# Transformer block with SSM, sparse attention, PEER experts, convolution mixer, MLP

A Trainium2 kernel in Tile, and a series of changes to it. Each change is traced through the code, then its result is given.

The kernel runs one block over 256 tokens, keeping the features in the two `xs` tiles. Weights come in halves by sync DMA into `"raw"` tiles, are split by ScalarE and VectorE into high and low F32R parts (`"wh"`, `"wl"`), and are multiplied by three TensorE products into one of three `"mm"` banks. In the expert phase, up tiles fill activation buffers from `free` while `pump` feeds selection pieces and gate steps from `todo` between them; the gates pass through `gdr`, `weigh` scales a group, and `down` accumulates it. Semaphores and slot waits come from the framework's dependency tracking, each tag having a fixed number of slots. `issue_after` places the VectorE work that `pump` takes from `todo` behind the newest weight split, and `load_behind` places the loads of `ada_tile` behind the newest weight load.

## The inputs

The reference program's inputs, by name, type and shape:

~~~text
x: float32 [1, 256, 2048]
c: float32 [1, 2048]
w_ada: float32 [1, 2048, 12288]
b_ada: float32 [1, 12288]
norm1_g: float32 [1, 2048]
norm2_g: float32 [1, 2048]
w_in: float32 [1, 2048, 3608]
w_out: float32 [1, 2048, 2048]
beta_ssm: float32 [1, 1024]
beta_attn: float32 [1, 1024]
ssm_lam_re: float32 [1, 64, 64]
ssm_lam_im: float32 [1, 64, 64]
ssm_log_dt: float32 [1, 64]
ssm_b_re: float32 [1, 64, 64, 16]
ssm_b_im: float32 [1, 64, 64, 16]
ssm_c_re: float32 [1, 64, 16, 64]
ssm_c_im: float32 [1, 64, 16, 64]
ssm_d: float32 [1, 64, 16]
ssm_w_glu: float32 [1, 1024, 1024]
ssm_b_glu: float32 [1, 1024]
cmp_pe_k: float32 [1, 32, 128]
cmp_w1_k: float32 [1, 4096, 256]
cmp_w2_k: float32 [1, 256, 128]
cmp_pe_v: float32 [1, 32, 128]
cmp_w1_v: float32 [1, 4096, 256]
cmp_w2_v: float32 [1, 256, 128]
rel_bias: float32 [32, 8]
peer_w_q: float32 [1, 2048, 2048]
peer_k1: float32 [1, 128, 128]
peer_k2: float32 [1, 128, 128]
peer_u: float32 [1, 16384, 2048]
peer_v: float32 [1, 16384, 2048]
final_g: float32 [2048]
g_mix_2: float32 [1, 2048]
w_in_2: float32 [1, 2048, 4352]
w_gate_2: float32 [1, 2048, 6144]
b_gate_2: float32 [1, 6144]
b_glu_2: float32 [1, 1536]
w_dw_a_2: float32 [1, 31, 768]
b_dw_a_2: float32 [1, 768]
ln_g_a_2: float32 [1, 768]
ln_b_a_2: float32 [1, 768]
w_a_out_2: float32 [1, 768, 2048]
w_pool_grp_2: float32 [1, 4, 128, 128]
pool_scale_2: float32 [1, 512]
w_b_out_2: float32 [1, 512, 2048]
w_dw_c_2: float32 [1, 3, 768]
w_c_out_2: float32 [1, 768, 2048]
w_o_2: float32 [1, 2048, 2048]
g_mlp_2: float32 [1, 2048]
w_up_2: float32 [1, 2048, 8192]
w_down_2: float32 [1, 8192, 2048]
g_final_2: float32 [2048]
~~~

## The kernel

This version passes the check below. Parts that the changes do not touch are left out, as marked.

~~~python
from collections import deque
from contextlib import ExitStack
import concourse.bass as bass
from concourse import mybir
F32 = mybir.dt.float32
F32R = mybir.dt.float32r
BF16 = mybir.dt.bfloat16
I32 = mybir.dt.int32
U32 = mybir.dt.uint32
AF = mybir.ActivationFunctionType
OP = mybir.AluOpType
AX = mybir.AxisListType
PSUM = bass.MemoryType.PSUM
DRAM = bass.MemoryType.DRAM
L = 256
D = 2048
KD = 16
EPS = 1e-6
NEG = -1e30
LOG2E = 1.4426950408889634
LN2_HI = 0.693359375
LN2_LO = -2.12194440e-4
MAGIC = 12582912.0
GE = 8
AHEAD = 7
PE_ADA = [4, 5, 6, 7, 0, 1, 2, 3, 8, 9, 10, 11]
DVE_ADA = list(range(48, 96))
NRAW, NW, NADR, NGT = 4, 3, 2, 18
GATE_COST, LEAD = 1.8, 2
SLOW = ([1] * 9, [0] * 4, [0] * 6 + [1] * 2, [2] * 4, [1] * 16)
PEER_PUMP, MIX_PUMP = (2.6, 2.6, 3.5), (1.8, 1.8, 2.0, 1.8)
VEC = {}
_at = 0
for _name, _n in (
    ("b_ada", 96), ("norm1", 16), ("norm2", 16), ("beta", 16), ("b_glu", 8), ("final", 16),
    ("g_mix", 16), ("b_gate", 48), ("b_glu2", 12), ("w_dw_a", 186), ("b_dw_a", 6), ("ln_g", 6),
    ("ln_b", 6), ("pool_scale", 4), ("w_dw_c", 18), ("g_mlp", 16), ("g_final", 16),
    ("pe_k", 32), ("pe_v", 32), ("ssm_d", 32),
):
    VEC[_name] = (_at, _n)
    _at += _n
NVEC = _at
CON = {}
_at = 0
for _name, _n in (
    ("ident", 128), ("iota", 128), ("valid", 30), ("decay", 64), ("invcnt", 64), ("rows32", 32),
    ("spread", 128), ("shift", 512), ("flip", 128), ("onehot", 384), ("fan", 256),
):
    CON[_name] = (_at, _n)
    _at += _n
NCON, NCON2 = CON["spread"][0], CON["flip"][0]
def program(tc, I, out):
    nc = tc.nc
    V, S, G, T = nc.vector, nc.scalar, nc.gpsimd, nc.tensor
    with ExitStack() as top:
        body(top, tc, nc, V, S, G, T, I, out)
def body(top, tc, nc, V, S, G, T, I, out):
    def pool(name, space=None, stack=top):
        kw = {} if space is None else {"space": space}
        if space != DRAM:
            kw["reuse_waits"] = "tile"
        return stack.enter_context(tc.tile_pool(name=name, bufs=1, **kw))
    cp = pool("cp")
    wp = pool("wp")
    hp = pool("hp")
    start_stack = ExitStack()
    banks = [start_stack.enter_context(tc.tile_pool(name="ps0", bufs=1, space=PSUM, reuse_waits="tile"))]
    dr = pool("dr", DRAM)
    uid = [0]
    def tl(p, shape, dt=F32, tag=None, bufs=1):
        uid[0] += 1
        return p.tile(shape, dt, name=f"{tag}_{uid[0]}", tag=tag, bufs=bufs)
    def mm_bank():
        return tl(banks[0], [128, 512], F32, "mm", 3)
    def aux_bank():
        return tl(banks[0], [128, 512], F32, "aux", 3 if len(banks) > 1 else 2)
    def acc_bank():
        return tl(banks[0], [128, 512], F32, "acc", 2)
    par = tl(cp, [128, 3, 32], F32, "par")
    nc.sync.dma_start(par, I["ssm_par"])
    con = tl(cp, [128, NCON], F32, "con")
    nc.sync.dma_start(con, I["con"][:, :NCON])
    vec = tl(cp, [128, NVEC], F32, "vec")
    nc.sync.dma_start(vec, I["vec"])
    def C(name):
        a, n = CON[name]
        return con[:, a:a + n]
    def VC(name):
        a, n = VEC[name]
        return vec[:, a:a + n]
# ... lines 91 to 97 left out
    def pump(us=2.8, nslow=1):
        if fill:
            fill.popleft()()
        purse[0] = min(purse[0] + us, 6.0)
        while todo and purse[0] > 0:
            cost, fn = todo.popleft()
            with tc.issue_after(last_split[0]):
                fn()
            purse[0] -= cost
        for _ in range(nslow):
            if slow:
                slow.popleft()()
    def flush(queue):
        while queue:
            fn = queue.popleft()
            (fn[1] if queue is todo else fn)()
    last_load, last_split = [None], [None]
    def ins_of(i):
        return getattr(i, "ins", i)
    def load_behind(dst, src):
        if last_load[0] is None:
            nc.sync.dma_start(dst, src)
        else:
            with tc.issue_after(ins_of(last_load[0])):
                nc.sync.dma_start(dst, src)
    def load_half(src):
        r = tl(wp, [128, 1024], F32, "raw", NRAW)
        last_load[0] = nc.sync.dma_start(r, src)
        wh = tl(wp, [128, 1024], F32R, "wh", NW)
        wl = tl(wp, [128, 1024], F32R, "wl", NW)
        S.activation(wh, r, AF.Copy)
        last_split[0] = ins_of(V.tensor_tensor(wl, r, wh.bitcast(F32), op=OP.subtract))
        return wh, wl
    def load_w(src):
        return [load_half(src[:, i * 1024:(i + 1) * 1024]) for i in range(2)]
    adp = [None]
    def big_raw():
        return tl(adp[0][0], [128, 2048], F32, "adr", adp[0][1])
    def block(halves, b):
        wh, wl = halves[b // 8]
        o = (b % 8) * 128
        return wh[:, o:o + 128], wl[:, o:o + 128]
    def mm3(p, w, x, st, sp):
        T.matmul(p, w[0], x[0], start=st, stop=False)
        T.matmul(p, w[0], x[1], start=False, stop=False)
        T.matmul(p, w[1], x[0], start=False, stop=sp)
    class Pair:
        def __init__(self, p, n, tag, bufs):
            self.h = [tl(p, [128, 8, L], F32R, tag, bufs) for _ in range((n + 7) // 8)]
            self.l = [tl(p, [128, 8, L], F32R, tag, bufs) for _ in range((n + 7) // 8)]
        def __getitem__(self, k):
            return self.h[k // 8][:, k % 8], self.l[k // 8][:, k % 8]
    def split(dst, src, eng=None):
        S.activation(dst[0], src, AF.Copy)
        V.tensor_tensor(dst[1], src, dst[0].bitcast(F32), op=OP.subtract)
    def gemm_tile(halves, blocks, x, ks=None):
        p = mm_bank()[:, :L]
        ks = list(range(len(blocks))) if ks is None else ks
        for i, (b, k) in enumerate(zip(blocks, ks)):
            mm3(p, block(halves, b), x[k], i == 0, i == len(blocks) - 1)
        return p
    def row_sum(acc):
        p = aux_bank()[:, :L]
        T.matmul(p, ones, acc, start=True, stop=True)
        return p
    def token_sum(acc):
        p = aux_bank()[:, :2]
        for i in range(2):
            T.matmul(p[:, i:i + 1], acc[:, 128 * i:128 * i + 128], ones[:, 0:1], start=True, stop=True)
        return p
    def small():
        return tl(cp, [128, 2], F32, "nsm", 12)
    def rsqrt_tok(m):
        y, t = small(), small()
        S.activation(y, m, AF.Sqrt)
        V.reciprocal(y, y)
        V.tensor_tensor(t, y, y, op=OP.mult)
        V.tensor_tensor(t, t, m, op=OP.mult)
        V.tensor_scalar(t, t, -0.5, 1.5, op0=OP.mult, op1=OP.add)
        V.tensor_tensor(y, y, t, op=OP.mult)
        return y
    def rstd_tok(p, n):
        m = small()
        V.tensor_scalar(m, p, 1.0 / n, EPS, op0=OP.mult, op1=OP.add)
        return rsqrt_tok(m)
    def spread_tok(y, turned=False):
        dg = tl(cp, [128, 2, 128], F32, "diag", 1)
        V.tensor_tensor(dg, ident.unsqueeze(1).to_broadcast([128, 2, 128]), y.unsqueeze(2).to_broadcast([128, 2, 128]),
                        op=OP.mult)
        p = aux_bank()[:, :L]
        T.matmul(p.rearrange("p (c j) -> p j c", j=4) if turned else p, ones, dg.rearrange("p i t -> p (i t)"),
                 start=True, stop=True)
        r = tl(cp, [128, L], F32, "nrm", 3)
        S.activation(r, p, AF.Copy)
        return r
    def rstd_of(acc, n, turned=False):
        return spread_tok(rstd_tok(token_sum(acc), n), turned)
    class SumSq:
        def __init__(self, scp):
            self.acc = tl(scp, [128, L], F32, "ssq", 2)
            self.scp = scp
            self.n = 0
        def add(self, src, scale=1.0, eng=V):
            if self.n == 0:
                S.activation(self.acc, src, AF.Square, scale=scale)
            else:
                t = tl(self.scp, [128, L], F32, "sqt", 2)
                S.activation(t, src, AF.Square, scale=scale)
                eng.tensor_tensor(self.acc, self.acc, t, op=OP.add)
            self.n += 1
    def scaled_pair(dst, src, gain, rstd, shift, scp):
        t = tl(scp, [128, L], F32, "hft", 2)
        V.scalar_tensor_tensor(t, src, gain, rstd, op0=OP.mult, op1=OP.mult)
        S.activation(dst[0], t, AF.Identity, bias=shift)
        V.scalar_tensor_tensor(dst[1], t, shift, dst[0].bitcast(F32), op0=OP.add, op1=OP.subtract)
    def gained(dst, src, gain):
        S.activation(dst[0], src, AF.Copy, scale=gain)
        V.scalar_tensor_tensor(dst[1], src, gain, dst[0].bitcast(F32), op0=OP.mult, op1=OP.subtract)
# ... lines 216 to 219 left out
    norm = cp
    def xtile():
        return tl(cp, [128, 8, L], F32, "b8", 3)
    craw = tl(cp, [128, 16], F32, "craw")
    nc.sync.dma_start(craw, I["c_fm"])
    csig = tl(cp, [128, 16], F32, "csig")
    S.activation(csig, craw, AF.Sigmoid)
# ... lines 227 to 231 left out
    def early_raw():
        n = turn[0] = turn[0] + 1
        if n % 4 == 3:
            return [xtile().rearrange("p a b -> p (a b)")]
        if n % 4 == 0:
            return [tl(kp, [128, 1024], F32, "t4", 2) for _ in range(2)]
        return [big_raw()]
# ... lines 239 to 259 left out
    def ada_block(b, early=True):
        for fn in ada_parts(b, early):
            fn()
    def cb_make():
        cb = xtile().rearrange("p a b -> p (a b)")
        nc.sync.dma_start(cb, I["c"].to_broadcast([128, D]))
        sg = big_raw()
        S.activation(sg, cb, AF.Sigmoid)
        V.tensor_tensor(cb, cb, sg, op=OP.mult)
        return cb
    def ada_tile(j):
        raw = big_raw()
        load_behind(raw, I["w_ada_dve"][DVE_ADA.index(j)])
        V.scalar_tensor_tensor(raw, raw, 1.0, cb, op0=OP.mult, op1=OP.mult, accum_out=ada[:, j:j + 1])
# ... lines 274 to 323 left out
    def smx(n, dt=F32):
        return tl(sp_, [128, n], dt, f"sm{n}", {32: 24, 64: 8, 96: 16}[n])
    def sm():
        return smx(32)
    lr, li, ld = par[:, 0], par[:, 1], par[:, 2]
    def tt(o, a, b, op):
        V.tensor_tensor(o, a, b, op=op)
        return o
    def expo(x, n_=32):
        def sm(dt=F32):
            return smx(n_, dt)
        t = sm()
# ... lines 336 to 351 left out
    def sincos(x, n_):
        def sm(dt=F32):
            return smx(n_, dt)
        n = sm()
# ... lines 356 to 396 left out
    def cmul(ore, oim, are, aim, bre, bim, t1, t2, minus=None, eng=V):
        eng.tensor_tensor(t1, are, bre, op=OP.mult)
        eng.tensor_tensor(t2, aim, bim, op=OP.mult)
        eng.tensor_tensor(ore, t1, t2, op=OP.subtract)
        eng.tensor_tensor(t1, are if minus is None else minus, bim, op=OP.mult)
        eng.tensor_tensor(t2, aim, bre, op=OP.mult)
        eng.tensor_tensor(oim, t1, t2, op=OP.add if minus is None else OP.subtract)
    def ssm_params():
# ... lines 405 to 446 left out
        for lev in range(2):
            P_ = ph[:, lev]
# ... lines 449 to 492 left out
        def a_(r):
            return apow[:, r, :, q0:q0 + 4].rearrange("p k i -> p i k").unsqueeze(3).to_broadcast([128, 4, 5, 16])
        def c_(r):
            return cst[:, r].unsqueeze(2).to_broadcast([128, 4, 5, 16])
# ... lines 497 to 499 left out
        def w_(r):
            return wt[:, 3, r, q0:q0 + 4].unsqueeze(2).to_broadcast([128, 4, 16])
# ... lines 502 to 509 left out
    FULL = list(range(16))
# ... lines 511 to 514 left out
    def t1k():
        return tl(sp_, [128, L], F32, "t1", 9)
    def by_row(d, q):
        return d[q].rearrange("j h i c -> (h i) j c")
    def ssm_store_u(t, p):
        u = t1k().rearrange("p (j c) -> p j c", j=4)
        S.activation(u, p.rearrange("p (c j) -> p j c", j=4), AF.Copy)
        for q in range(2):
            nc.scalar.dma_start(by_row(udr[t], q), u[64 * q:64 * q + 64])
        nc.gpsimd.dma_start(bias[:, t], udr[t].rearrange("q j h i c -> (q j h) (i c)"))
# ... lines 525 to 553 left out
        def ph_(lev, r):
            p = ph[:, lev, r, q0:q0 + 4]
            return (p.unsqueeze(2) if lev == 0 else p.unsqueeze(3)).to_broadcast([128, 4, 8, 8])
        def v8(x):
            return x.rearrange("p (i a b) -> p i a b", i=4, a=8)
# ... lines 559 to 575 left out
        def c63(x):
            return x.rearrange("p (i c) -> p i c", i=4)[:, :, 0:63]
# ... lines 578 to 651 left out
    def compress(s):
        got = {}
        def part(c):
# ... lines 655 to 688 left out
            else:
                q = aux_bank()[:, :256].rearrange("p (g d) -> p g d", g=2)
                for g in range(2):
                    for m in range(2):
# ... lines 693 to 696 left out
    gate = tl(ap_, [128, 2, 32], F32, "gate")
    p = aux_bank()[:, :64].rearrange("p (i g) -> p i g", i=2)
    for i in range(2):
        T.transpose(p[:, i], gsig[:, i * 128:(i + 1) * 128], ident[:32, :32])
    V.tensor_copy(gate, p)
    def relative():
        rb = tl(ap_, [33, 8], F32, "rb")
        V.memset(rb, NEG)
        nc.sync.dma_start(rb[0:32], I["rel_bias"])
        p = aux_bank()[:8, :384]
        T.matmul(p, rb, con2[:33, 128:512], start=True, stop=True)
        rv = tl(ap_, [8, 384], F32, "rv")
        V.tensor_copy(rv, p)
        rdr = tl(dr, [8, 384], F32, "rdr")
        nc.sync.dma_start(rdr, rv)
        for hh in range(8):
            hk = tl(ap_, [128, L], F32, "t1", 8)
            nc.sync.dma_start(hk, bass.AP(tensor=rdr.tensor, offset=rdr.offset + hh * 384, ap=[[1, 128], [1, L]]))
            p = aux_bank()[:, :L]
            T.matmul(p, con2[:, 0:128], hk, start=True, stop=True)
            S.activation(bias[:, hh], p, AF.Copy)
    vsw = tl(ap_, [128, 2, 512], F32, "vsw")
    for f in range(4):
        vt = tl(ap_, [128, L], F32, "t1", 8)
        S.activation(vt, gemm_tile(load_w(win[17 + f]), FULL, h1), AF.Copy)
        p = aux_bank()[:, :L].rearrange("p (i d) -> p i d", i=2)
        for i in range(2):
            T.transpose(p[:, i], vt[:, 128 * i:128 * i + 128], ident)
# ... lines 725 to 731 left out
    def q_tile(f):
        qy[f] = tl(ap_, [128, L], F32, "qy", 11)
        S.activation(qy[f], gemm_tile(load_w(win[9 + f]), FULL, h1), AF.Copy, scale=128.0 ** -0.5)
        pump(0, SLOW[2][f])
    def compressed(g):
        p2 = aux_bank()[:, :256].rearrange("p (i t) -> p i t", i=2)
        for i in range(2):
            nk = 7 if i == 0 else 15
            p = aux_bank()[:, :64].rearrange("p (h n) -> p h n", h=4)
            for hd in range(4):
                T.matmul(p[:, hd, :15], qy[4 * g + hd][:, i * 128:(i + 1) * 128], kc[:, g, 0:15], start=True, stop=True)
# ... lines 743 to 762 left out
    def attend_a(hd):
        soft[hd] = []
        for i in range(2):
            n = 128 * (i + 1)
            p = aux_bank()[:, :2 * n].rearrange("p (b s) -> p b s", b=2)
            T.matmul(p, qy[hd][:, i * 128:(i + 1) * 128], ksw[:, hd // 4, :, :n], start=True, stop=True)
            lg = tl(ap_, [128, 2, n], F32, f"lg{i}", 3)
# ... lines 770 to 778 left out
            for b in range(2):
                S.activation(lg[:, b], lg[:, b], AF.Copy, scale=sm2[:, b:b + 1])
            soft[hd].append(lg)
    def attend_b(hd):
        g = hd // 4
        pts = []
        for i, lg in enumerate(soft.pop(hd)):
            pt = aux_bank()[:, :256 * (i + 1)].rearrange("p (b s t) -> p b s t", b=2, t=128)
            for b in range(2):
                for s in range(i + 1):
                    T.transpose(pt[:, b, s], lg[:, b, s * 128:(s + 1) * 128], ident)
            pts_ = tl(ap_, [128, 2, i + 1, 128], F32, f"pts{i}", 2)
            S.activation(pts_, pt, AF.Copy)
            pts.append(pts_)
        po = acc_bank()[:, :L]
        r = 32 * (hd % 4)
        T.matmul(po, vc[r:r + 32, g], ptc[r:r + 32, g], start=True, stop=False)
        for i in range(2):
            for b in range(2):
                for s in range(i + 1):
                    T.matmul(po[:, i * 128:(i + 1) * 128], vsw[:, s, b * 256 + g * 128:b * 256 + g * 128 + 128],
                             pts[i][:, b, s], start=False, stop=(i == 1 and b == 1 and s == 1))
        ss_a.add(po)
        mixed[8 + hd] = tl(ap_, [128, L], F32R, "qy", 11), ql[hd // 4][:, hd % 4]
        gained(mixed[8 + hd], po, VC("beta")[:, 8 + hd:9 + hd])
    q_tile(0)
    q_tile(1)
# ... lines 806 to 815 left out
    compressed(1)
    zp = Pair(hp, 8, "hp", 4)
    for t in range(8):
        split(zp[t], z8[:, t])
    ss_s = SumSq(norm)
    zm = Pair(hp, 8, "hp", 4)
    for c in range(4):
        hv = load_w(I["w_glu"][c])
        for f in range(2):
# ... lines 825 to 828 left out
            o = tl(ap_, [128, L], F32, "t1", 8)
            V.tensor_tensor(o, z8[:, t], sg, op=OP.mult)
            ss_s.add(o)
            mixed[t] = zm[t]
            gained([v.rearrange("p (c j) -> p j c", j=4) for v in zm[t]], o.rearrange("p (j c) -> p j c", j=4),
                   VC("beta")[:, t:t + 1])
        if c == 0:
# ... lines 836 to 844 left out
    V.tensor_tensor(g1, ada[:, 32:48], VC("b_ada")[:, 32:48], op=OP.add)
    xs = [xtile() for _ in range(2)]
    for i in range(2):
        nc.sync.dma_start(xs[i], I["x"][:, i * 8:(i + 1) * 8, :])
    ss2 = SumSq(norm)
    def out_tile(d):
        hv = load_w(I["w_out"][d])
        p = mm_bank().rearrange("p (s t) -> p s t", s=2)
        for s in (1, 0):
            for k in range(8 * s, 8 * s + 8):
                mm3(p[:, s], block(hv, k), mixed[k], k == 8 * s, k == 8 * s + 7)
        return p
    ahead = deque([out_tile(0)])
    rs = [None, rstd_of(ss_a.acc, 1024)]
    for d in range(16):
        if d < 15:
            ahead.append(out_tile(d + 1))
        if d == 0:
            rs[0] = rstd_of(ss_s.acc, 1024, True)
        p = ahead.popleft()
        xt = xs[d // 8][:, d % 8]
        t1, t2 = tl(ap_, [128, L], F32, "t1", 8), tl(ap_, [128, L], F32, "t1", 8)
        V.tensor_tensor(t1, p[:, 1], rs[1], op=OP.mult)
        V.tensor_tensor(t2, p[:, 0], rs[0], op=OP.mult)
        G.tensor_tensor(t1, t1, t2, op=OP.add)
        V.scalar_tensor_tensor(xt, t1, g1[:, d:d + 1], xt, op0=OP.mult, op1=OP.add)
        ss2.add(xt, eng=G if d < 15 else V)
        pump(0, SLOW[4][d])
    flush(slow)
    gain2 = tl(cp, [128, 16], F32, "gain2")
    V.tensor_tensor(gain2, ada[:, 64:80], VC("b_ada")[:, 64:80], op=OP.add)
    V.scalar_tensor_tensor(gain2, gain2, 1.0, VC("norm2"), op0=OP.add, op1=OP.mult)
    sh2 = tl(cp, [128, 16], F32, "sh2")
    V.tensor_tensor(sh2, ada[:, 48:64], VC("b_ada")[:, 48:64], op=OP.add)
    rstd2 = rstd_of(ss2.acc, D)
    b1.close()
    pp = ExitStack()
    pe = pool("pe", stack=pp)
    xdr = tl(dr, [128, 16, L], F32, "xdr")
    for i in range(2):
        nc.sync.dma_start(xdr[:, 8 * i:8 * i + 8], xs[i])
    h2 = Pair(hp, 16, "hp", 4)
    for k in range(KD):
        scaled_pair(h2[k], xs[k // 8][:, k % 8], gain2[:, k:k + 1], rstd2, sh2[:, k:k + 1], norm)
    acts = {}
    free = [tl(pe, [128, GE, L], F32, f"act{i}") for i in range(AHEAD - 2)]
    free[2:2] = xs
    eslot = tl(pe, [128, 3, L], F32, "eslot")
    se_stack = ExitStack()
    se_ = pool("sel", stack=se_stack)
    keys = tl(se_, [128, 2, 128], F32, "keys")
    nc.sync.dma_start(keys, I["peer_keys"])
    iota = C("iota")
    iota16 = tl(se_, [128, 16], BF16, "iota16")
    V.tensor_copy(iota16, iota[:, 0:16])
    v12 = [tl(se_, [128, 8, 2, 16], F32, "v12", 2) for _ in range(2)]
    i12 = [tl(se_, [128, 8, 2, 16], U32, "i12", 2) for _ in range(2)]
    sv = [tl(se_, [128, 8, 16], F32, "sv", 2) for _ in range(2)]
    si = [tl(se_, [128, 8, 16], U32, "si", 2) for _ in range(2)]
    def top16(vals, idx, src, n):
        V.max(vals[:, 0:8], src)
        V.max_index(idx[:, 0:8], vals[:, 0:8], src)
        rest = tl(se_, [128, 128], F32, "rest", 2)[:, :n]
        V.match_replace(rest, vals[:, 0:8], src, -3.0e38)
        V.max(vals[:, 8:16], rest)
        V.max_index(idx[:, 8:16], vals[:, 8:16], rest)
    def select(hd, q1, q2):
        for i in range(2):
            p = aux_bank()[:, :256]
            T.matmul(p[:, 0:128], q1[:, i * 128:(i + 1) * 128], keys[:, 0], start=True, stop=True)
            T.matmul(p[:, 128:256], q2[:, i * 128:(i + 1) * 128], keys[:, 1], start=True, stop=True)
            sc = tl(se_, [128, 2, 128], F32, "sc", 2)
            S.activation(sc.rearrange("p a b -> p (a b)"), p, AF.Copy)
            for a in range(2):
                yield
                top16(v12[i][:, hd, a], i12[i][:, hd, a], sc[:, a], 128)
            yield
            cand = tl(se_, [128, 88], F32, "cand", 2)
            for r0, nr, w, at in ((0, 1, 16, 0), (1, 3, 8, 16), (4, 12, 4, 40)):
                V.tensor_tensor(cand[:, at:at + nr * w].rearrange("p (r c) -> p r c", r=nr),
                                v12[i][:, hd, 0, r0:r0 + nr].unsqueeze(2).to_broadcast([128, nr, w]),
                                v12[i][:, hd, 1, 0:w].unsqueeze(1).to_broadcast([128, nr, w]), op=OP.add)
            top16(sv[i][:, hd], si[i][:, hd], cand, 88)
            yield
    esel = [tl(se_, [128, 3, 128], F32, "esel", 2) for _ in range(2)]
    def slots(i, h0, nh):
# ... lines 931 to 951 left out
        num = tl(se_, [128, nh, 2, 16], BF16, "num", 1)
        V.tensor_copy(num, i12[i][:, heads])
        for a in range(2):
            yield
            hot = tl(se_, [128, n, 16], BF16, "hot", 1)
            V.tensor_tensor(hot, rc[:, a].unsqueeze(2).to_broadcast([128, n, 16]),
                            iota16.unsqueeze(1).to_broadcast([128, n, 16]), op=OP.is_equal)
            h4 = hot.rearrange("p (h s) r -> p h s r", h=nh)
            V.tensor_tensor(h4, h4, num[:, :, a].unsqueeze(2).to_broadcast([128, nh, 16, 16]), op=OP.mult)
            yield
            for m in (8, 4, 2):
                V.tensor_tensor(hot[:, :, 0:m], hot[:, :, 0:m], hot[:, :, m:2 * m], op=OP.add)
            V.tensor_tensor(es[:, a], hot[:, :, 0], hot[:, :, 1], op=OP.add)
        yield
        e = sv[i][:, heads]
        top = tl(se_, [128, nh], F32, "first", 1)
        V.tensor_copy(top, e[:, :, 0])
        V.tensor_tensor(e, e, top.unsqueeze(2).to_broadcast([128, nh, 16]), op=OP.subtract)
        S.activation(e, e, AF.Exp)
        se = tl(se_, [128, nh], F32, "se", 1)
        V.tensor_reduce(se, e, axis=AX.X, op=OP.add)
        V.reciprocal(se, se)
        V.tensor_tensor(es[:, 2].rearrange("p (h s) -> p h s", h=nh), e, se.unsqueeze(2).to_broadcast([128, nh, 16]), op=OP.mult)
        yield
        if h0 + nh < 8:
            return
        p = aux_bank()[:, :384].rearrange("p (a t) -> p a t", a=3)
        for a in range(3):
            T.transpose(p[:, a], esel[i][:, a], ident)
        S.activation(eslot[:, :, i * 128:(i + 1) * 128], p, AF.Copy)
    def in_pieces(run, n, cost):
        for _ in range(n):
            todo.append((cost, lambda: next(run, None)))
    NG = 128 // GE
    gdr = tl(dr, [16, 128, 128, 16], F32, "gdr")
    gst = {}
    def up_tile(g, e):
        if e == 0:
            acts[g] = free.pop(0)
        p = gemm_tile(load_w(I["peer_u"][g * GE + e]), FULL, h2)
        S.activation(acts[g][:, e], p, AF.Gelu_apprx_tanh)
    rows = deque()
    def gate_rows(q):
        t = 4 * q
        io = iota.unsqueeze(1).to_broadcast([128, 4, 128])
        def fan(col):
            return col[:, t:t + 4].unsqueeze(2).to_broadcast([128, 4, 128])
        oh2 = tl(ga, [128, 4, 128], F32R, "oh2", LEAD + 1)
        oh1 = tl(ga, [128, 4, 128], F32, "oh1", 2)
        row = tl(ga, [128, 4, 2, 128], F32R, "row", LEAD + 1)
        V.tensor_tensor(oh1, io, fan(eslot[:, 0]), op=OP.is_equal)
        V.tensor_tensor(oh2, io, fan(eslot[:, 1]), op=OP.is_equal)
        for j in range(4):
            S.activation(row[:, j, 0], oh1[:, j], AF.Copy, scale=gh[:, t + j:t + j + 1].bitcast(F32))
        G.tensor_tensor(row[:, :, 1], oh1, fan(gl), op=OP.mult)
        rows.append((oh2, row))
    def gate_tokens(q):
        if q % 4 == 0:
            gst[0] = tl(ga, [128, 128, 16], F32, "gst", 2)
        oh2, row = rows.popleft()
        for i in range(2):
            p = (acc_bank if i else aux_bank)().rearrange("p (t a e) -> p t a e", t=2, a=2)
            for j in range(2):
                T.matmul(p[:, j].rearrange("p a e -> p (a e)"), oh2[:, 2 * i + j],
                         row[:, 2 * i + j].rearrange("p a e -> p (a e)"), start=True, stop=True)
            at = 4 * (q % 4) + 2 * i
            o = gst[0][:, :, at:at + 2].rearrange("p e t -> p t e")
            S.activation(o, p[:, :, 0], AF.Copy)
            V.tensor_tensor(o, p[:, :, 1], o, op=OP.add)
        if q % 4 == 3:
            nc.sync.dma_start(gdr[q // 4], gst[0])
    def gate_step(q):
        if q >= LEAD:
            gate_tokens(q - LEAD)
        if q < 64:
            gate_rows(q)
    def gates_of(g):
        gt = tl(pw, [128, 16, GE, 16], F32, "p8", 5)
        nc.sync.dma_start(gt, gdr[:, :, g * GE:(g + 1) * GE, :].rearrange("b p e t -> p b e t"))
        return gt
    def weigh(g, gt):
        a = acts.pop(g)
        w = Pair(pw, GE, "p8", 5)
        for q in range(4):
            sl = slice(q * GE // 4, (q + 1) * GE // 4)
            V.tensor_tensor(a[:, sl].rearrange("p e (b t) -> p e b t", t=16), a[:, sl].rearrange("p e (b t) -> p e b t", t=16),
                            gt[:, :, sl].rearrange("p b e t -> p e b t"), op=OP.mult)
            S.activation(w.h[0][:, sl], a[:, sl], AF.Copy)
            V.tensor_tensor(w.l[0][:, sl], a[:, sl], w.h[0][:, sl].bitcast(F32), op=OP.subtract)
        free.append(a)
        return w
    def down(src, w, d_done):
        for dp in range(8):
            hv = load_w(src[dp])
            for f in range(2):
                p = gemm_tile(hv, list(range(8 * f, 8 * f + 8)), w)
                d_done(2 * dp + f, p)
    ups = deque((g, e) for g in range(NG) for e in range(GE))
    for hd in range(8):
        qs = []
        for a in range(2):
            q = tl(se_, [128, L], F32, "pq", 4)
            S.activation(q, gemm_tile(load_w(I["peer_w_q"][2 * hd + a]), FULL, h2), AF.Copy)
            qs.append(q)
            pump(PEER_PUMP[0])
        in_pieces(select(hd, *qs), 8, 0.9)
        if hd >= 2:
            up_tile(*ups.popleft())
            pump(PEER_PUMP[0])
        if hd % 4 == 3:
            for i in range(2):
                in_pieces(slots(i, hd - 3, 4), 8, 0.9)
    while todo:
        up_tile(*ups.popleft())
        pump(PEER_PUMP[1])
    se_stack.close()
    ga_stack = ExitStack()
    ga = pool("gates", stack=ga_stack)
    gh, gl = tl(ga, [128, L], F32R, "gh"), tl(ga, [128, L], F32, "gl")
    S.activation(gh, eslot[:, 2], AF.Copy)
    V.tensor_tensor(gl, eslot[:, 2], gh.bitcast(F32), op=OP.subtract)
    for q in range(64 + LEAD):
        todo.append((GATE_COST, lambda q=q: gate_step(q)))
    while todo:
        up_tile(*ups.popleft())
        pump(PEER_PUMP[2])
    ga_stack.close()
    pw = pool("pw", stack=pp)
    ss3, ss4 = SumSq(norm), SumSq(norm)
    gmix = tl(cp, [128, 16], F32, "gmix")
    V.tensor_tensor(gmix, VC("final"), VC("g_mix"), op=OP.mult)
    def moe_done(d, p):
        xt, sm = xs[d // 8][:, d % 8], total[d // 8][:, d % 8]
        if g == 0:
            S.activation(sm, p, AF.Copy)
            return
        if g < NG - 1:
            V.tensor_tensor(sm, p, sm, op=OP.add)
            if g == NG - 2:
                V.scalar_tensor_tensor(xt, sm, g2[:, d:d + 1], xt, op0=OP.mult, op1=OP.add)
            return
        V.scalar_tensor_tensor(xt, p, g2[:, d:d + 1], xt, op0=OP.mult, op1=OP.add)
        eng = G if d < 14 else V
        ss3.add(xt, eng=eng)
        ss4.add(xt, scale=VC("final")[:, d:d + 1], eng=eng)
        gained(last[d], xt, gmix[:, d:d + 1])
    adp[0] = pw, 1
    g2 = tl(cp, [128, 16], F32, "g2")
    gt = gates_of(0)
    for _ in range(2):
        up_tile(*ups.popleft())
    w = weigh(0, gt)
    wn = weigh(1, gates_of(1))
    while len(ups) > (NG - AHEAD) * GE:
        up_tile(*ups.popleft())
    total = [free.pop(0) for _ in range(2)]
    for g in range(NG):
        if g:
            w = wn if g == 1 else weigh(g, gates_of(g))
        if 1 <= g <= 8:
            for j in range(2):
                ada_tile(78 + 2 * g + j)
        if g == NG - 2:
            V.tensor_tensor(g2, ada[:, 80:96], VC("b_ada")[:, 80:96], op=OP.add)
            for i in range(2):
                nc.sync.dma_start(xs[i], xdr[:, 8 * i:8 * i + 8])
        if g == NG - 1:
            h = last = Pair(hp, 16, "hp", 4)
        down(I["peer_v"][g], w, moe_done)
        for e in range(GE):
            if g > 1 and ups:
                up_tile(*ups.popleft())
    p3 = token_sum(ss3.acc)
    m4 = small()
    V.tensor_scalar(m4, p3, EPS / D, EPS * EPS, op0=OP.mult, op1=OP.add)
    V.scalar_tensor_tensor(m4, token_sum(ss4.acc), 1.0 / D, m4, op0=OP.mult, op1=OP.add)
    rab = spread_tok(rsqrt_tok(m4))
    ra = spread_tok(rstd_tok(p3, D))
    pp.close()
    p2_ = ExitStack()
    b2 = pool("b2", stack=p2_)
    abc = Pair(b2, 16, "B8", 4)
    early_stack = ExitStack()
    b2e = pool("b2e", stack=early_stack)
    def u1():
        return tl(b2e, [128, L], F32, "u1", 8)
    def later(cost, fn, *a, **kw):
        todo.append((cost, lambda: fn(*a, **kw)))
    r2 = tl(b2e, [128, L], F32, "r2")
    V.tensor_tensor(r2, rab, rab, op=OP.mult)
    def rescale(k):
        xt = xs[k // 8][:, k % 8]
        V.scalar_tensor_tensor(xt, xt, VC("final")[:, k:k + 1], ra, op0=OP.mult, op1=OP.mult)
    w_in2 = I["w_in2"]
    ua = tl(b2e, [128, 6, 30 + L], F32, "ua")
    V.memset(ua[:, :, 0:30], 0.0)
    va = tl(b2e, [128, 6, L], F32, "va")
    mu = tl(b2e, [128, L], F32, "mu")
    wa = VC("w_dw_a").rearrange("p (i k) -> p i k", i=6)
    def conv_a(i):
        def first():
            V.tensor_scalar(va[:, i], ua[:, i, 0:L], wa[:, i, 0:1], VC("b_dw_a")[:, i:i + 1], op0=OP.mult, op1=OP.add)
        def tap(k):
            V.scalar_tensor_tensor(va[:, i], ua[:, i, k:k + L], wa[:, i, k:k + 1], va[:, i], op0=OP.mult, op1=OP.add)
        def total():
            if i == 0:
                V.tensor_copy(mu, va[:, 0])
            else:
                V.tensor_tensor(mu, mu, va[:, i], op=OP.add)
        later(0.4, first)
        for k in range(1, 31):
            later(0.35, tap, k)
        later(0.35, total)
    for i in range(6):
        pa = gemm_tile(load_w(w_in2[2 * i]), FULL, h)
        ta = u1()
        V.tensor_tensor(ta, pa, rab, op=OP.mult)
        pump(MIX_PUMP[0])
        pg = gemm_tile(load_w(w_in2[2 * i + 1]), FULL, h)
        sg = u1()
        V.tensor_tensor(sg, pg, rab, op=OP.mult)
        S.activation(sg, sg, AF.Sigmoid, bias=VC("b_glu2")[:, 6 + i:7 + i])
        V.scalar_tensor_tensor(ua[:, i, 30:], ta, VC("b_glu2")[:, i:i + 1], sg, op0=OP.add, op1=OP.mult)
        pump(MIX_PUMP[0])
        conv_a(i)
    for k in range(KD):
# ... lines 1178 to 1180 left out
    for i in range(6):
        gc = u1()
        S.activation(gc, gemm_tile(load_w(w_in2[12 + 2 * i]), FULL, h), AF.Copy)
        pump(MIX_PUMP[1])
        px = gemm_tile(load_w(w_in2[13 + 2 * i]), FULL, h)
        cin = tl(b2e, [128, 2 + L], F32, "cin", 2)
# ... lines 1187 to 1193 left out
        V.tensor_tensor(co, co, rab, op=OP.mult)
        convs.append(co)
        pump(MIX_PUMP[1] - 0.8)
    for i in range(6):
        t = u1()
        V.tensor_tensor(t, gemm_tile(load_w(w_in2[24 + i]), FULL, h), convs[i], op=OP.mult)
        split(abc[10 + i], t)
        pump(MIX_PUMP[0])
    wg = tl(b2e, [128, 4, 128], F32, "wg")
    nc.sync.dma_start(wg, I["w_pool"])
    def pooled(g, zb):
        w = 2 << g
# ... lines 1206 to 1215 left out
        V.tensor_tensor(po[:, 0:16], po[:, 0:16], zb[:, 0:16], op=OP.subtract)
        p = aux_bank()[:, :L]
        T.matmul(p, wg[:, g], po, start=True, stop=True)
        t = u1()
        S.activation(t, p, AF.Copy, scale=VC("pool_scale")[:, g:g + 1])
        split(abc[6 + g], t)
    for g in range(4):
        zb = u1()
        V.tensor_tensor(zb, gemm_tile(load_w(w_in2[30 + g]), FULL, h), rab, op=OP.mult)
        pump(MIX_PUMP[3])
        todo.appendleft((2.5, lambda g=g, zb=zb: pooled(g, zb)))
    ln = {}
    def ln_mean():
        ln["mean"] = tl(b2e, [128, L], F32, "mu2")
        S.activation(ln["mean"], row_sum(mu), AF.Copy, scale=1.0 / 768)
        ln["ss"] = SumSq(norm)
    def ln_center(i):
        V.tensor_tensor(va[:, i], va[:, i], ln["mean"], op=OP.subtract)
        ln["ss"].add(va[:, i])
    def ln_rstd():
        ln["r"] = rstd_of(ln["ss"].acc, 768)
    def ln_silu(i):
        t = u1()
        V.scalar_tensor_tensor(t, va[:, i], VC("ln_g")[:, i:i + 1], ln["r"], op0=OP.mult, op1=OP.mult)
        sg = u1()
        S.activation(sg, t, AF.Sigmoid, bias=VC("ln_b")[:, i:i + 1])
        V.scalar_tensor_tensor(t, t, VC("ln_b")[:, i:i + 1], sg, op0=OP.add, op1=OP.mult)
        split(abc[i], t)
# ... lines 1244 to 1251 left out
    def gate_row(d):
        gates[d] = []
        for b in range(3):
            gt = tl(b2, [128, L], F32, "gt", NGT)
            V.tensor_tensor(gt, gemm_tile(load_w(I["w_gate"][3 * d + b]), FULL, h), rab, op=OP.mult)
            S.activation(gt, gt, AF.Sigmoid, bias=VC("b_gate")[:, 16 * b + d:16 * b + d + 1])
            gates[d].append(gt)
            if todo:
                pump(MIX_PUMP[2])
    def merge(d):
        if not branch:
            early_stack.close()
            branch["merged"] = Pair(pool("b2l", stack=p2_), 16, "mg", 4)
        hv = load_w(I["w_abc"][d])
        gts = gates.pop(d)
        for b, (lo, hi) in enumerate(((0, 6), (6, 10), (10, 16))):
            bl = list(range(lo, hi))
# ... lines 1269 to 1274 left out
    for d in range(16):
        gate_row(d)
        if len(gates) * 3 + 3 > NGT:
            flush(todo)
        for _ in range(2):
            if not todo and at <= d:
                merge(at)
                at += 1
    while at < 16:
        merge(at)
        at += 1
    merged = branch["merged"]
    ss5 = SumSq(norm)
    hm = Pair(hp, 16, "hp", 4)
    for d in range(16):
        p = gemm_tile(load_w(I["w_o"][d]), FULL, merged)
        xt = xs[d // 8][:, d % 8]
        V.tensor_tensor(xt, p, xt, op=OP.add)
        ss5.add(xt)
        gained(hm[d], xt, VC("g_mlp")[:, d:d + 1])
    r5 = rstd_of(ss5.acc, D)
    p2_.close()
# ... lines 1297 to 1300 left out
    def mlp_up(g):
        hid[g] = Pair(ml, 8, "hid", 6)
        for e in range(8):
            p = gemm_tile(load_w(I["w_up"][8 * g + e]), FULL, hm)
            t = tl(ml, [128, L], F32, "m1", 4)
            V.tensor_tensor(t, p, r5, op=OP.mult)
            V.scalar_tensor_tensor(t, t, 0.0, t, op0=OP.max, op1=OP.mult)
            split(hid[g][e], t)
    mlp_up(0)
    for g in range(8):
        if g + 1 < 8:
            mlp_up(g + 1)
        def mlp_done(d, p, last=(g == 7)):
            xt = xs[d // 8][:, d % 8]
            V.tensor_tensor(xt, p, xt, op=OP.add)
            if last:
                ss6.add(xt)
                S.activation(xt, xt, AF.Copy, scale=VC("g_final")[:, d:d + 1])
        down(I["w_down"][g], hid.pop(g), mlp_done)
    r6 = rstd_of(ss6.acc, D)
    for d in range(16):
        xt = xs[d // 8][:, d % 8]
        (G if d % 8 in (1, 6) else V).tensor_tensor(xt, xt, r6, op=OP.mult)
        if d % 2:
            nc.sync.dma_start(out[d - 1:d + 1].rearrange("d p t -> p d t"), xs[d // 8][:, d % 8 - 1:d % 8 + 1])
    p3_.close()
def _fm(w, blocks=None):
    import numpy as np
    k, f = w.shape
    return np.ascontiguousarray(w.reshape(k // 128, 128, f // 128, 128).transpose(2, 1, 0, 3)).reshape(f // 128, 128, k)
def _cols(v):
    return v.reshape(-1, 128).T
def _spread(w, axis):
    import numpy as np
    w = np.moveaxis(w, axis, 0)
    v = w.reshape((-1, 4, 2, 16) + w.shape[1:])
    v = np.moveaxis(v, 1, 3).reshape(w.shape)
    return np.moveaxis(v, 0, axis)
# ... lines 1339 to 1363 left out
    def st(v):
        return v.reshape(32, 2, 64).transpose(1, 2, 0).reshape(128, 32)
# ... lines 1366 to 1438 left out
def kernel(**inputs):
# ... lines 1440 to 1445 left out
    I = {k[3:]: nc.dram_tensor(k, v.shape, mybir.dt.from_np(v.dtype), kind="ExternalInput").ap() for k, v in arrays.items()}
    out = nc.dram_tensor("out_0", (16, 128, L), F32, kind="ExternalOutput").ap()
# ... lines 1448 to 1453 left out
~~~

## The check

Each version is built for the chip and then run in the instruction-level simulator with its race detector on. The run must end, and the outputs must be finite and agree with the reference within bounds. A version can fail by a data race (a PSUM bank conflict among them), a semaphore race, a deadlock, NaN or inf, wrong values, a read of memory that it has not written, or a refusal by the build. The simulator fills memory that was never written with NaN and refuses most reads of bytes that still belong to an earlier tile. Tile gives a tile its slot at its first write; tiles of one tag take their slots in the order in which the code first writes them, while other ready work may be reordered; a deadlock over slots is found when the kernel is built.

## Change 1, to the kernel above

~~~diff
--- before.py
+++ after.py
@@ -28,7 +28,7 @@
 NRAW, NW, NADR, NGT = 4, 3, 2, 18
 GATE_COST, LEAD = 1.8, 2
 SLOW = ([1] * 9, [0] * 4, [0] * 6 + [1] * 2, [2] * 4, [1] * 16)
-PEER_PUMP, MIX_PUMP = (2.6, 2.6, 3.5), (1.8, 1.8, 2.0, 1.8)
+PEER_PUMP, MIX_PUMP = (2.6, 3.4, 3.1), (1.8, 1.8, 2.0, 1.8)
 VEC = {}
 _at = 0
 for _name, _n in (
@@ -887,8 +887,8 @@
     for k in range(KD):
         scaled_pair(h2[k], xs[k // 8][:, k % 8], gain2[:, k:k + 1], rstd2, sh2[:, k:k + 1], norm)
     acts = {}
-    free = [tl(pe, [128, GE, L], F32, f"act{i}") for i in range(AHEAD - 2)]
-    free[2:2] = xs
+    free = [tl(pe, [128, GE, L], F32, f"act{i}") for i in range(AHEAD - 3)]
+    free[2:2] = [xtile(), *xs]
     eslot = tl(pe, [128, 3, L], F32, "eslot")
     se_stack = ExitStack()
     se_ = pool("sel", stack=se_stack)
@@ -1072,9 +1072,11 @@
     V.tensor_tensor(gl, eslot[:, 2], gh.bitcast(F32), op=OP.subtract)
     for q in range(64 + LEAD):
         todo.append((GATE_COST, lambda q=q: gate_step(q)))
+    n0 = len(ups)
     while todo:
         up_tile(*ups.popleft())
         pump(PEER_PUMP[2])
+    print("ups", 128 - n0, n0 - len(ups))
     ga_stack.close()
     pw = pool("pw", stack=pp)
     ss3, ss4 = SumSq(norm), SumSq(norm)
~~~

The change alters two `PEER_PUMP` budgets, prints a tile count, and puts a new `xtile()` third in `free` in place of one `pe` tile. Two things are to be checked: whether no tile with a later reader, such as `cb` in `ada_tile`, holds the `"b8"` slot that `xtile()` needs, and whether `xs` hold no pending activations when `xdr` is reloaded into them.

`xtile()` asks for tag `"b8"`, which has 3 slots. `xs` hold two of them and are read until the stores to `out`. The third holds `cb`, which `cb_make` took from `xtile()`; its last reader is `ada_tile(95)`, traced at `g == 8`. The new tile serves group 2, so the Gelu write of `up_tile(2, 0)` waits for `ada_tile(95)`.

That reader's `raw` comes through `load_behind`, behind the newest weight load. Weight loads need one of 4 `"raw"` slots, freed by splits into 3 `"wh"` and 3 `"wl"` slots, freed by matmuls into 3 `"mm"` banks. Groups 0 to 6 are all traced before `down`. `up_tile(2, 0)` to `up_tile(2, 2)` keep the 3 banks until their Gelu writes, so `up_tile(2, 3)` gets none, the weight loads stop, and `ada_tile(95)` never gets its data. The circle is closed.

After `total` takes two buffers, five rotate. The last groups in `xs` are 13 and 14, and both `weigh` calls precede the load from `xdr`, so that place holds.

Verdict: it deadlocks.

Result: the version deadlocked.

~~~text
DeadlockException: Deadlock detected!
Tile b8_1174_6343 (needed by I-9062, InstActivation from kernel.py::992) is waiting for a slot of tag 'b8' of pool 'cp' (bufs=3); all of that tag's slots are held by b8_342_1670, b8_950_5035, b8_951_5036.
Tile mm_1633_9302 (needed by I-9303, InstMatmult from kernel.py::141) is waiting for a slot of tag 'mm' of pool 'ps' (bufs=3); all of that tag's slots are held by mm_1585_9013, mm_1603_9116, mm_1615_9198.
Tile wh_1648_9400 (needed by I-9402, InstActivation from kernel.py::128) is waiting for a slot of tag 'wh' of pool 'wp' (bufs=3); all of that tag's slots are held by wh_1628_9292, wh_1631_9298, wh_1645_9394.
[cut]
~~~

## Change 2, to the kernel above

~~~diff
--- before.py
+++ after.py
@@ -22,13 +22,13 @@
 LN2_LO = -2.12194440e-4
 MAGIC = 12582912.0
 GE = 8
-AHEAD = 7
+AHEAD = 8
 PE_ADA = [4, 5, 6, 7, 0, 1, 2, 3, 8, 9, 10, 11]
 DVE_ADA = list(range(48, 96))
 NRAW, NW, NADR, NGT = 4, 3, 2, 18
 GATE_COST, LEAD = 1.8, 2
 SLOW = ([1] * 9, [0] * 4, [0] * 6 + [1] * 2, [2] * 4, [1] * 16)
-PEER_PUMP, MIX_PUMP = (2.6, 2.6, 3.5), (1.8, 1.8, 2.0, 1.8)
+PEER_PUMP, MIX_PUMP = (2.6, 3.4, 3.1), (1.8, 1.8, 2.0, 1.8)
 VEC = {}
 _at = 0
 for _name, _n in (
@@ -887,8 +887,8 @@
     for k in range(KD):
         scaled_pair(h2[k], xs[k // 8][:, k % 8], gain2[:, k:k + 1], rstd2, sh2[:, k:k + 1], norm)
     acts = {}
-    free = [tl(pe, [128, GE, L], F32, f"act{i}") for i in range(AHEAD - 2)]
-    free[2:2] = xs
+    free = [tl(pe, [128, GE, L], F32, f"act{i}") for i in range(AHEAD - 3)]
+    free[2:2] = [xtile(), *xs]
     eslot = tl(pe, [128, 3, L], F32, "eslot")
     se_stack = ExitStack()
     se_ = pool("sel", stack=se_stack)
@@ -1010,7 +1010,7 @@
             gst[0] = tl(ga, [128, 128, 16], F32, "gst", 2)
         oh2, row = rows.popleft()
         for i in range(2):
-            p = (acc_bank if i else aux_bank)().rearrange("p (t a e) -> p t a e", t=2, a=2)
+            p = aux_bank().rearrange("p (t a e) -> p t a e", t=2, a=2)
             for j in range(2):
                 T.matmul(p[:, j].rearrange("p a e -> p (a e)"), oh2[:, 2 * i + j],
                          row[:, 2 * i + j].rearrange("p a e -> p (a e)"), start=True, stop=True)
@@ -1072,9 +1072,11 @@
     V.tensor_tensor(gl, eslot[:, 2], gh.bitcast(F32), op=OP.subtract)
     for q in range(64 + LEAD):
         todo.append((GATE_COST, lambda q=q: gate_step(q)))
+    n0 = len(ups)
     while todo:
         up_tile(*ups.popleft())
         pump(PEER_PUMP[2])
+    print("ups", 128 - n0, n0 - len(ups))
     ga_stack.close()
     pw = pool("pw", stack=pp)
     ss3, ss4 = SumSq(norm), SumSq(norm)
~~~

The change raises `AHEAD` to 8, adds a new `xtile()` to `free`, puts both gate products in `aux_bank()`, retunes `PEER_PUMP` and prints a tile count. Two things are to be checked: whether a `"b8"` slot is released for `xtile()` before `ada_tile` last reads `cb`, and whether every group held in `xs` is weighed before `xdr` is loaded there.

Tag `"b8"` has 3 slots. Two belong to `xs`, read until the end of the kernel, and one to `cb`, read last by `ada_tile(95)` at `g == 8`. The fresh `xtile()` is third in `free`, so group 2 writes it, and groups 0 to 7 are traced before the first `down`. No slot is released before that write.

`up_tile(2, 0)`, `up_tile(2, 1)` and `up_tile(2, 2)` therefore keep all 3 `"mm"` banks. Later `up_tile` matmuls find no bank, the 3 `"wh"` slots stay full, then the 4 `"raw"` slots. `load_behind` puts the data of `ada_tile(95)` behind those weight loads, so `cb` is never released: a deadlock.

Six buffers rotate once `total` has taken two: groups 2, 8 and 14 use the new tile, and groups 3, 9 and 15 use `xs[0]`. Group 15 is filled at `g == 9`, and the load from `xdr` at `g == 14` overwrites it before `weigh` reads it. That second fault would give wrong values, but the deadlock is met first, while building.

Verdict: it deadlocks.

Result: the version deadlocked.

~~~text
DeadlockException: Deadlock detected!
Tile b8_1175_6344 (needed by I-9063, InstActivation from kernel.py::992) is waiting for a slot of tag 'b8' of pool 'cp' (bufs=3); all of that tag's slots are held by b8_342_1670, b8_950_5035, b8_951_5036.
Tile mm_1634_9303 (needed by I-9304, InstMatmult from kernel.py::141) is waiting for a slot of tag 'mm' of pool 'ps' (bufs=3); all of that tag's slots are held by mm_1586_9014, mm_1604_9117, mm_1616_9199.
Tile wh_1649_9401 (needed by I-9403, InstActivation from kernel.py::128) is waiting for a slot of tag 'wh' of pool 'wp' (bufs=3); all of that tag's slots are held by wh_1629_9293, wh_1632_9299, wh_1646_9395.
[cut]
~~~

## Change 3, to the kernel above

~~~diff
--- before.py
+++ after.py
@@ -26,9 +26,9 @@
 PE_ADA = [4, 5, 6, 7, 0, 1, 2, 3, 8, 9, 10, 11]
 DVE_ADA = list(range(48, 96))
 NRAW, NW, NADR, NGT = 4, 3, 2, 18
-GATE_COST, LEAD = 1.8, 2
+GATE_COST, LEAD = 1.8, 1
 SLOW = ([1] * 9, [0] * 4, [0] * 6 + [1] * 2, [2] * 4, [1] * 16)
-PEER_PUMP, MIX_PUMP = (2.6, 2.6, 3.5), (1.8, 1.8, 2.0, 1.8)
+PEER_PUMP, MIX_PUMP = (2.6, 3.6, 3.6), (1.8, 1.8, 2.0, 1.8)
 VEC = {}
 _at = 0
 for _name, _n in (
@@ -887,8 +887,6 @@
     for k in range(KD):
         scaled_pair(h2[k], xs[k // 8][:, k % 8], gain2[:, k:k + 1], rstd2, sh2[:, k:k + 1], norm)
     acts = {}
-    free = [tl(pe, [128, GE, L], F32, f"act{i}") for i in range(AHEAD - 2)]
-    free[2:2] = xs
     eslot = tl(pe, [128, 3, L], F32, "eslot")
     se_stack = ExitStack()
     se_ = pool("sel", stack=se_stack)
@@ -985,9 +983,10 @@
     NG = 128 // GE
     gdr = tl(dr, [16, 128, 128, 16], F32, "gdr")
     gst = {}
+    AHEAD = 5
     def up_tile(g, e):
         if e == 0:
-            acts[g] = free.pop(0)
+            acts[g] = tl(pe, [128, GE, L], F32, "act", AHEAD)
         p = gemm_tile(load_w(I["peer_u"][g * GE + e]), FULL, h2)
         S.activation(acts[g][:, e], p, AF.Gelu_apprx_tanh)
     rows = deque()
@@ -1010,7 +1009,7 @@
             gst[0] = tl(ga, [128, 128, 16], F32, "gst", 2)
         oh2, row = rows.popleft()
         for i in range(2):
-            p = (acc_bank if i else aux_bank)().rearrange("p (t a e) -> p t a e", t=2, a=2)
+            p = aux_bank().rearrange("p (t a e) -> p t a e", t=2, a=2)
             for j in range(2):
                 T.matmul(p[:, j].rearrange("p a e -> p (a e)"), oh2[:, 2 * i + j],
                          row[:, 2 * i + j].rearrange("p a e -> p (a e)"), start=True, stop=True)
@@ -1025,20 +1024,17 @@
             gate_tokens(q - LEAD)
         if q < 64:
             gate_rows(q)
-    def gates_of(g):
-        gt = tl(pw, [128, 16, GE, 16], F32, "p8", 5)
+    def weigh(g):
+        gt = tl(pw, [128, 16, GE, 16], F32, "p8", 4)
         nc.sync.dma_start(gt, gdr[:, :, g * GE:(g + 1) * GE, :].rearrange("b p e t -> p b e t"))
-        return gt
-    def weigh(g, gt):
         a = acts.pop(g)
-        w = Pair(pw, GE, "p8", 5)
+        w = Pair(pw, GE, "p8", 4)
         for q in range(4):
             sl = slice(q * GE // 4, (q + 1) * GE // 4)
             V.tensor_tensor(a[:, sl].rearrange("p e (b t) -> p e b t", t=16), a[:, sl].rearrange("p e (b t) -> p e b t", t=16),
                             gt[:, :, sl].rearrange("p b e t -> p e b t"), op=OP.mult)
             S.activation(w.h[0][:, sl], a[:, sl], AF.Copy)
             V.tensor_tensor(w.l[0][:, sl], a[:, sl], w.h[0][:, sl].bitcast(F32), op=OP.subtract)
-        free.append(a)
         return w
     def down(src, w, d_done):
         for dp in range(8):
@@ -1077,49 +1073,44 @@
         pump(PEER_PUMP[2])
     ga_stack.close()
     pw = pool("pw", stack=pp)
+    while len(ups) > (NG - AHEAD) * GE:
+        up_tile(*ups.popleft())
     ss3, ss4 = SumSq(norm), SumSq(norm)
     gmix = tl(cp, [128, 16], F32, "gmix")
     V.tensor_tensor(gmix, VC("final"), VC("g_mix"), op=OP.mult)
+    last = {}
     def moe_done(d, p):
-        xt, sm = xs[d // 8][:, d % 8], total[d // 8][:, d % 8]
+        xt = xs[d // 8][:, d % 8]
         if g == 0:
-            S.activation(sm, p, AF.Copy)
+            S.activation(xt, p, AF.Copy)
             return
         if g < NG - 1:
-            V.tensor_tensor(sm, p, sm, op=OP.add)
+            V.tensor_tensor(xt, p, xt, op=OP.add)
             if g == NG - 2:
-                V.scalar_tensor_tensor(xt, sm, g2[:, d:d + 1], xt, op0=OP.mult, op1=OP.add)
+                V.scalar_tensor_tensor(xt, xt, g2[:, d:d + 1], last["x"][d // 8][:, d % 8], op0=OP.mult, op1=OP.add)
             return
         V.scalar_tensor_tensor(xt, p, g2[:, d:d + 1], xt, op0=OP.mult, op1=OP.add)
         eng = G if d < 14 else V
         ss3.add(xt, eng=eng)
         ss4.add(xt, scale=VC("final")[:, d:d + 1], eng=eng)
-        gained(last[d], xt, gmix[:, d:d + 1])
+        gained(last["h"][d], xt, gmix[:, d:d + 1])
     adp[0] = pw, 1
     g2 = tl(cp, [128, 16], F32, "g2")
-    gt = gates_of(0)
-    for _ in range(2):
-        up_tile(*ups.popleft())
-    w = weigh(0, gt)
-    wn = weigh(1, gates_of(1))
-    while len(ups) > (NG - AHEAD) * GE:
-        up_tile(*ups.popleft())
-    total = [free.pop(0) for _ in range(2)]
     for g in range(NG):
-        if g:
-            w = wn if g == 1 else weigh(g, gates_of(g))
+        w = weigh(g)
         if 1 <= g <= 8:
             for j in range(2):
                 ada_tile(78 + 2 * g + j)
         if g == NG - 2:
             V.tensor_tensor(g2, ada[:, 80:96], VC("b_ada")[:, 80:96], op=OP.add)
+            last["x"] = [tl(pe, [128, 8, L], F32, "act", AHEAD) for _ in range(2)]
             for i in range(2):
-                nc.sync.dma_start(xs[i], xdr[:, 8 * i:8 * i + 8])
+                nc.sync.dma_start(last["x"][i], xdr[:, 8 * i:8 * i + 8])
         if g == NG - 1:
-            h = last = Pair(hp, 16, "hp", 4)
+            h = last["h"] = Pair(hp, 16, "hp", 4)
         down(I["peer_v"][g], w, moe_done)
         for e in range(GE):
-            if g > 1 and ups:
+            if ups:
                 up_tile(*ups.popleft())
     p3 = token_sum(ss3.acc)
     m4 = small()
~~~

The change replaces `free` with a five-slot `"act"` tag, accumulates in `xs`, cuts `"p8"` to four slots and `LEAD` to 1, and retunes `PEER_PUMP`. Two things are to be checked: whether the groups `up_tile` opens before `weigh(0)` can proceed with five `"act"` slots, and whether four `"p8"` slots let each `weigh` finish without waiting on a later `down`.

Five `"act"` slots cover groups 0 to 4, which is 40 up tiles. `todo` receives 96 pieces of 0.9 and 65 gate steps of 1.8. In the `hd` loop 20 pumps follow the first piece, worth at most 6.0 + 19 × 2.6 = 55.4. The last step starts only after 86.4 + 115.2 = 201.6 is spent, so 41 further pumps of 3.6 are needed, one up tile each. With the loop's 6, at least 47 precede `weigh(0)`.

`up_tile(5, 0)` therefore needs a slot, and `weigh(0)` is the first to release one. `weigh(0)` reads all 16 blocks of `gdr`, and the VectorE adds of the last gate step are placed by `issue_after(last_split[0])` behind the split of `up_tile(5, 6)` or later. But `up_tile(5, 0)` to `up_tile(5, 2)` keep the 3 `"mm"` banks, and the next three weight halves fill `"wh"`. That split never runs, which closes the circle.

Each `weigh` takes three `"p8"` tiles. For each, the last reader of the fourth tile before it is an earlier `weigh` or `down`, so four suffice.

Verdict: it deadlocks.

Result: the version deadlocked.

~~~text
DeadlockException: Deadlock detected!
Tile act_2007_11504 (needed by I-11566, InstActivation from kernel.py::991) is waiting for a slot of tag 'act' of pool 'pe' (bufs=5); all of that tag's slots are held by act_1256_6844, act_1472_8309, act_1584_9029, act_1725_9854, act_1866_10679.
Tile mm_2066_11826 (needed by I-11827, InstMatmult from kernel.py::141) is waiting for a slot of tag 'mm' of pool 'ps' (bufs=3); all of that tag's slots are held by mm_2014_11517, mm_2031_11620, mm_2049_11723.
Tile wh_2082_11925 (needed by I-11927, InstActivation from kernel.py::128) is waiting for a slot of tag 'wh' of pool 'wp' (bufs=3); all of that tag's slots are held by wh_2061_11816, wh_2064_11822, wh_2079_11919.
[cut]
~~~

## Change 4, to the kernel above

~~~diff
--- before.py
+++ after.py
@@ -28,7 +28,7 @@
 NRAW, NW, NADR, NGT = 4, 3, 2, 18
 GATE_COST, LEAD = 1.8, 2
 SLOW = ([1] * 9, [0] * 4, [0] * 6 + [1] * 2, [2] * 4, [1] * 16)
-PEER_PUMP, MIX_PUMP = (2.6, 2.6, 3.5), (1.8, 1.8, 2.0, 1.8)
+PEER_PUMP, MIX_PUMP = (2.6, 3.4, 3.1), (1.8, 1.8, 2.0, 1.8)
 VEC = {}
 _at = 0
 for _name, _n in (
@@ -1010,7 +1010,7 @@
             gst[0] = tl(ga, [128, 128, 16], F32, "gst", 2)
         oh2, row = rows.popleft()
         for i in range(2):
-            p = (acc_bank if i else aux_bank)().rearrange("p (t a e) -> p t a e", t=2, a=2)
+            p = aux_bank().rearrange("p (t a e) -> p t a e", t=2, a=2)
             for j in range(2):
                 T.matmul(p[:, j].rearrange("p a e -> p (a e)"), oh2[:, 2 * i + j],
                          row[:, 2 * i + j].rearrange("p a e -> p (a e)"), start=True, stop=True)
@@ -1072,9 +1072,11 @@
     V.tensor_tensor(gl, eslot[:, 2], gh.bitcast(F32), op=OP.subtract)
     for q in range(64 + LEAD):
         todo.append((GATE_COST, lambda q=q: gate_step(q)))
+    n0 = len(ups)
     while todo:
         up_tile(*ups.popleft())
         pump(PEER_PUMP[2])
+    print("ups", 128 - n0, n0 - len(ups))
     ga_stack.close()
     pw = pool("pw", stack=pp)
     ss3, ss4 = SumSq(norm), SumSq(norm)
~~~

The change retunes two `PEER_PUMP` budgets, takes both gate products in `gate_tokens` from `aux_bank()`, and prints how many up tiles were issued. Two things are to be checked: whether the groups opened before `weigh(0)` stay within the seven buffers of `free`, and whether each `"aux"` slot's readers can finish without waiting on the tile that next takes that slot.

`free` holds seven buffers, enough for 56 up tiles. `todo` gets 96 pieces of 0.9 and 66 gate steps of 1.8. In the `hd` loop the purse reaches its cap of 6.0, and 19 more pumps of 2.6 make 55.4: 62 pieces run, the purse is -0.4, and 6 up tiles are issued. The other 34 pieces take 9 pumps of 3.4, ending at -0.4. The gate steps take 38 pumps of 3.1, since 117.4 exceeds 65 × 1.8 = 117.0. That is 53, and two more before `weigh(0)` make 55, all in groups 0 to 6.

Each gate product has two readers, `S.activation(o, p[:, :, 0], AF.Copy)` and `V.tensor_tensor(o, p[:, :, 1], o, op=OP.add)`. They write `gst[0]`, whose slot was last used two blocks earlier and is freed by a store already traced. The add sits behind a weight split already traced, which leads back through `"wh"` and `"mm"` to Gelu writes into buffers that their groups own. Nothing waits on a later `"aux"` tile, so the slots rotate. The `print` only runs on the host.

Verdict: it passes the check.

Result: the version passed the check.

## Change 5, on top of change 4

~~~diff
--- before.py
+++ after.py
@@ -1010,7 +1010,7 @@
             gst[0] = tl(ga, [128, 128, 16], F32, "gst", 2)
         oh2, row = rows.popleft()
         for i in range(2):
-            p = aux_bank().rearrange("p (t a e) -> p t a e", t=2, a=2)
+            p = (acc_bank if i else aux_bank)().rearrange("p (t a e) -> p t a e", t=2, a=2)
             for j in range(2):
                 T.matmul(p[:, j].rearrange("p a e -> p (a e)"), oh2[:, 2 * i + j],
                          row[:, 2 * i + j].rearrange("p a e -> p (a e)"), start=True, stop=True)
~~~

The change makes `gate_tokens` take its second product from `acc_bank()` again, while the first stays in `aux_bank()`. Two things are to be checked: whether each `"acc"` slot is released by its `S.activation` and `V.tensor_tensor` readers before a later gate step's matmul writes it, and whether the `"mm"`, `"aux"` and `"acc"` slots together fit the PSUM banks in this phase.

Each gate step from `LEAD` on takes one `"acc"` tile, and the tag has 2 slots, so a step's second product takes the slot used two steps earlier. That tile's readers are the `S.activation` and `V.tensor_tensor` of its own step. They write `gst[0]`, with 2 slots, the older freed by a store to `gdr` traced before. The add is queued behind `last_split[0]`, a weight split also traced before, whose chain ends in Gelu writes into buffers already popped from `free`. The matmul's `oh2` and `row` were made two steps earlier and have 3 slots. Every wait points backwards, so the matmul gets its bank after both reads.

`mm_bank` has 3 slots, `aux_bank` at most 3 and `acc_bank` 2, each of `[128, 512]` F32, or 2 KiB per partition. That is 8 banks, and the Trainium skill's PSUM page gives 8 banks of 2 KiB per partition. `attend_b` uses `"acc"` too, so no tag is added. The two matmuls of a product write separate 256-column halves without accumulating, so the bank's contents stay right.

Verdict: it passes the check.

Result: the version passed the check.
